# Two-layer sequence model with attention, SSM, mLSTM, gMLP and routed experts

A Trainium2 kernel in raw Bass, and a series of changes to it. Each change is traced through the code, then its result is given.

Each engine runs its own program, and every hand-over between engines is a semaphore count. Dense weights pass through a ring of 12 slots counted by `landed` and `used`, and `BankRing` hands out PSUM banks by a fixed plan in which `claim` waits for the earlier reader of the bank. The last part is a mixture of experts: router and ranks first, then a loop of `n_pairs` passes with two experts each. In a pass the tensor engine gathers tokens into `psum[4]`, projects up into `psum[5]`, projects down into `psum[6]` and `psum[7]`, and scatters `yg` through `scwT` into `psum[0]` to `psum[3]`. The scalar engine copies banks to `xg` and `yg` and takes the Tanh, while the vector engine builds `gat` and `scw`, copies `scwT` and writes `hx`.

## The inputs

The reference program's inputs, by name, type and shape:

~~~text
x: float32 [1, 256, 1024]
mem: float32 [1, 256, 1024]
norm_mix_pre: float32 [1, 1024]
norm_mix_post: float32 [1, 1024]
w_in: float32 [1, 1024, 4096]
b_gate: float32 [1, 2048]
ssm_a_re: float32 [1, 32, 64]
ssm_a_im: float32 [1, 32, 64]
ssm_log_dt: float32 [1, 32]
ssm_b_re: float32 [1, 32, 64, 16]
ssm_b_im: float32 [1, 32, 64, 16]
ssm_c_re: float32 [1, 32, 16, 64]
ssm_c_im: float32 [1, 32, 16, 64]
ssm_d: float32 [1, 512]
ssm_w_glu: float32 [1, 512, 512]
ssm_b_glu: float32 [1, 512]
w_branch_attn: float32 [1, 512, 1024]
w_branch_ssm: float32 [1, 512, 1024]
w_out: float32 [1, 1024, 1024]
norm_xa_pre: float32 [1, 1024]
norm_xa_post: float32 [1, 1024]
norm_mem: float32 [1, 1024]
xa_wq: float32 [1, 1024, 1024]
xa_wk: float32 [1, 1024, 1024]
xa_wv: float32 [1, 1024, 1024]
xa_wo: float32 [1, 1024, 1024]
norm_ffn_pre: float32 [1, 1024]
norm_ffn_post: float32 [1, 1024]
ffn_w_up: float32 [1, 1024, 5632]
ffn_conv_w: float32 [1, 3, 5632]
ffn_conv_b: float32 [1, 5632]
ffn_w_down: float32 [1, 2816, 1024]
norm1_g_2: float32 [1, 1024]
w_in_2: float32 [1, 1024, 3080]
conv_qk_2: float32 [1, 4, 1024]
b_igate_2: float32 [1, 4]
b_fgate_2: float32 [1, 4]
g_mlstm_out_2: float32 [1, 512]
g_gmlp_v_2: float32 [1, 512]
w_spatial_2: float32 [1, 8, 128, 128]
b_spatial_2: float32 [1, 8, 128]
g_gmlp_out_2: float32 [1, 512]
w_out_2: float32 [1, 1024, 1024]
norm2_g_2: float32 [1, 1024]
w_router_group_2: float32 [1, 1024, 4]
b_router_group_2: float32 [1, 4]
w_router_expert_2: float32 [1, 1024, 32]
b_router_expert_2: float32 [1, 32]
w_gate_2: float32 [1, 32, 1024, 512]
w_up_2: float32 [1, 32, 1024, 512]
w_down_2: float32 [1, 32, 512, 1024]
final_g_2: float32 [1024]
~~~

## The kernel

This version passes the check below. Parts that the changes do not touch are left out, as marked.

~~~python
from contextlib import ExitStack
import numpy as np
import concourse.bass as bass
from concourse import mybir
ALU = mybir.AluOpType
ACT = mybir.ActivationFunctionType
F32 = mybir.dt.float32
I32 = mybir.dt.int32
AX = mybir.AxisListType
P = 128
D = 1024
T = 256
KT = D // P
TT = T // P
RING = 12
UNIT = 8 * P
EPS = 1e-6
HEADS = 8
HD = 64
STILES = 16
XH = 4
FT = 22
MH = 4
GG = 8
NE = 32
EG = 8
NG = 4
CAP = 64
MAXR = T // CAP
PAIRS = NE // 2
FE = 512
TWO_PI_HI = 6.28125
TWO_PI_LO = 2 * np.pi - 6.28125
ROUND = 12582912.0
GELU_C = 0.044715
GELU_K = float(np.sqrt(2 / np.pi))
RSQRT_SEED = 0x5F3759DF
UNITS = []
# ... lines 39 to 51 left out
UNIT_AT = {key: n for n, key in enumerate(UNITS)}
DENSE = len(UNITS)
PER_EXPERT = 12
assert DENSE % RING == 0 and PER_EXPERT % RING == 0
COLS = {}
for name, width in (("mix_pre", 8), ("mix_post", 8), ("xa_pre", 8), ("xa_post", 8), ("mem", 8), ("ffn_pre", 8),
                    ("ffn_post", 8), ("norm1", 8), ("norm2", 8), ("final", 8), ("b_gate", 16), ("d", 4),
                    ("b_glu", 4), ("conv0", 44), ("conv1", 44), ("conv2", 44), ("conv_b", 44), ("qk0", 8),
                    ("qk1", 8), ("qk2", 8), ("qk3", 8), ("g_mlstm", 4), ("g_v", 4), ("g_gmlp", 4)):
    COLS[name] = sum(w for _, w in COLS.values()), width
NCOLS = sum(w for _, w in COLS.values())
NORMS = ["mix_pre", "mem", "mix_post", "xa_pre", "xa_post", "ffn_pre", "ffn_post", "norm1", "norm2", "final"]
class BankRing:
    def __init__(self, banks, plan, freed):
        self.banks, self.plan, self.freed = banks, plan, freed
        self.at = {key: n for n, (key, _) in enumerate(plan)}
    def bank(self, key):
        return self.banks[self.at[key] % len(self.banks)]
    def claim(self, pe, key):
        before = self.at[key] - len(self.banks)
        if before >= 0:
            reader = self.plan[before][1]
            pe.wait_ge(self.freed[reader], sum(r == reader for _, r in self.plan[:before + 1]))
    def read(self, key):
        reader = self.plan[self.at[key]][1]
        return self.freed[reader], sum(r == reader for _, r in self.plan[:self.at[key] + 1])
def program(nc, dram, out):
    with ExitStack() as ctx:
        def sb(name, shape, dt=F32):
            return ctx.enter_context(nc.sbuf_tensor(name, shape, dt))
        def sem(name):
            return ctx.enter_context(nc.semaphore(name))
# ... lines 84 to 93 left out
        half_ones = sb("half_ones", [P, 2])
        head_sel = sb("head_sel", [MH, MH, P])
        slots = sb("slots", [P, CAP])
        cols = sb("cols", [P, NCOLS])
# ... lines 98 to 105 left out
        def view(start, *shape, parts=P):
            n = int(np.prod(shape))
            v = arena[0:parts, start:start + n]
            if len(shape) == 1:
                return v
            names = "abcd"[:len(shape)]
            sizes = {names[i]: shape[i] for i in range(len(shape))}
            return v.rearrange(f"p ({' '.join(names)}) -> p {' '.join(names)}", **sizes)
# ... lines 114 to 144 left out
        v2 = view(0, TT, 512)
        qk2 = view(1024, 8, T)
        qraw = view(3072, 2, 2, T + 4)
        qs = view(4112, 2, 2, T)
# ... lines 149 to 156 left out
        bsp = view(13328, 4, P)
        ifr = view(13840, 10, T, parts=MH)
        gT = view(16400, TT, MH)
        decay = view(16408, 384)
        st2 = view(16792, 384)
# ... lines 162 to 164 left out
        w_if = view(19736, KT, 8)
        b_if = view(19800, 2, parts=MH)
        vsum = view(19804, 2)
        qt = view(19808, 2, 2, T)
# ... lines 169 to 183 left out
        scw = view(3600, TT, 2 * CAP)
        scwT = view(3856, T)
        xg = view(4112, 2, KT, CAP)
        ht = view(5136, 2, 4, CAP)
        hx = view(5648, 2, 4, CAP)
        yg = view(6160, D)
        cnt = view(7184, 4)
        zero = view(7200, 512)
        res = view(7712, KT, T)
        rounds = sb("rounds", [1, 1], I32)
        psum = [ctx.enter_context(nc.psum_tensor(f"psum{i}", [P, 512], F32)) for i in range(8)]
        STAT = psum[7]
# ... lines 196 to 222 left out
        qk_raw, qk_conv, qk_th, qk_ready = sem("qk_raw"), sem("qk_conv"), sem("qk_tanh"), sem("qk_ready")
        rows_done, dec_in, dec_exp, s2_done, s2_ready = (sem("rows_done"), sem("decay_in"), sem("decay_exp"),
                                                         sem("scores2_done"), sem("scores2_ready"))
        em_copied, num_done, hm_ready, hsq = sem("em_copied"), sem("num_done"), sem("hm_ready"), sem("head_squares")
# ... lines 227 to 230 left out
        rt_max, rt_exp, sel_ready, rank_done, rank_ready = (sem("router_max"), sem("router_exp"), sem("sel_ready"),
                                                            sem("rank_done"), sem("rank_ready"))
        rounds_ready, y_zeroed = sem("rounds_ready"), sem("y_zeroed")
        g_ready, gath_done, xg_ready, hid_th, hx_ready = (sem("gather_ready"), sem("gather_done"), sem("xg_ready"),
                                                          sem("expert_tanh"), sem("hx_ready"))
        yg_ready, scw_ready, scwT_done, scwT_ready, scat_done = (sem("yg_ready"), sem("scatter_ready"),
                                                                 sem("scatterT_done"), sem("scatterT_ready"),
                                                                 sem("scatter_done"))
# ... lines 239 to 248 left out
        pplan += [(("xo", i), "dve") for i in range(4)] + [(("dn", i), "dve") for i in range(4)]
        pplan += [(("v2", i), "act") for i in range(2)] + [(("qk2", i), "act") for i in range(4)]
        pplan += [(("vg", i), "act") for i in range(2)] + [(("ug", i), "act") for i in range(2)]
        pplan += [(("o2", i), "act") for i in range(2)] + [(("out2", i), "dve") for i in range(4)]
# ... lines 253 to 269 left out
        xplan += [(("if", 0), "dve"), (("gT", 0), "act")]
        for i in range(MH + 1):
            if i < MH:
                xplan += [(("rows", i), "act")]
            if i >= 1:
                xplan += [(("num", i - 1), "dve")]
            if i < MH:
                xplan += [(("s2", i), "dve")]
        xplan += [(("mix", i), "dve") for i in range(2)] + [(("hsum", 0), "dve")]
        xplan += [(("hspread", i), "dve") for i in range(4)]
# ... lines 280 to 282 left out
        def col(name, i=0):
            start = COLS[name][0] + i
            return cols[:, start:start + 1]
# ... lines 286 to 310 left out
        def _(pool):
            n = [0]
            def link(ins):
                n[0] += 1
                ins.then_inc(pool_chain, 1)
                pool.wait_ge(pool_chain, n[0])
# ... lines 317 to 335 left out
            link(pool.affine_select(out=head_sel[:], in_=head_sel[:], compare_op=ALU.is_equal, fill=0.0, base=0,
                                    pattern=[[-1, MH], [0, P]], channel_multiplier=1))
            link(pool.affine_select(out=half_ones[:, 0:1], in_=half_ones[:, 0:1], compare_op=ALU.is_gt, fill=0.0,
                                    base=64, pattern=[[0, 1]], channel_multiplier=-1))
# ... lines 340 to 348 left out
            pool.iota(slots[:], pattern=[[1, CAP]], base=0, channel_multiplier=0,
                      allow_small_or_imprecise_dtypes=True).then_inc(consts, 1)
            pool.wait_ge(used, UNIT_AT["dn", FT - 1] + 1)
            pool.dma_start(mixw, dram["mixw"]).then_inc(s_par2, 16)
# ... lines 353 to 362 left out
        def _(act):
            n = [0]
            def link(ins):
                n[0] += 1
                ins.then_inc(act_chain, 1)
                act.wait_ge(act_chain, n[0])
            def square_input(norm, src):
                if norm:
                    act.wait_ge(sums, norm)
                for i in range(4):
                    act.activation(sq[:, 2 * i:2 * i + 2], src[:, 2 * i:2 * i + 2], ACT.Square).then_inc(squares, 1)
            def square_banks(norm, key, unit):
                act.wait_ge(sums, norm)
                for i in range(4):
                    act.wait_ge(used, UNIT_AT[unit(i)] + 1)
                    act.activation(sq[:, 2 * i:2 * i + 2].rearrange("p a t -> p (a t)"), pb.bank((key, i))[:],
                                   ACT.Square).then_inc(squares, 1)
            def copy_spread(norm):
                act.wait_ge(spread, norm + 1)
                act.copy(rb[:], STAT[:, T:2 * T]).then_inc(rb_ready, 1)
            def evict(key, unit, dst, scale=None):
                act.wait_ge(used, UNIT_AT[unit] + 1)
                if scale is None:
                    act.copy(dst, pb.bank(key)[:]).then_inc(p_freed["act"], 1)
                else:
                    act.mul(dst, pb.bank(key)[:], scale).then_inc(p_freed["act"], 1)
            def two(v, i):
                return v[:, 2 * i:2 * i + 2].rearrange("p a t -> p (a t)")
# ... lines 391 to 515 left out
            act.wait_ge(gt_done, 1)
            act.copy(gT, xb.bank(("gT", 0))[:, 0:TT * MH].rearrange("p (a b) -> p a b", a=TT)
                     ).then_inc(x_freed["act"], 1)
            for i in range(4):
                act.wait_ge(used, UNIT_AT[("qk2", 2 * i + 1)] + 1)
                if i >= 2:
                    act.wait_ge(qk_ready, i - 1)
                bank = pb.bank(("qk2", i))
                act.copy(qraw[:, i % 2, :, 4:4 + T], bank[:].rearrange("p (c t) -> p c t", c=2))
                for c in range(2):
# ... lines 526 to 529 left out
            def gelu2(g, key, unit, keep, scratch):
                act.wait_ge(used, UNIT_AT[unit] + 1)
                act.copy(keep, pb.bank(key)[:])
                act.activation(scratch, pb.bank(key)[:], ACT.Square).then_inc(p_freed["act"], 1)
                act.wait_ge(gelu_in, g + 1)
                act.activation(scratch, scratch, ACT.Tanh, scale=GELU_K * GELU_C).then_inc(gelu_th, 1)
# ... lines 536 to 542 left out
            for i in range(2):
                act.wait_ge(used, UNIT_AT[("o2", 2 * i + 1)] + 1)
                act.activation(two(so, i), pb.bank(("o2", i))[:], ACT.Tanh, scale=0.5).then_inc(p_freed["act"], 1)
            for i in range(MH):
                act.wait_ge(dec_in, i + 1)
                act.activation(decay, decay, ACT.Exp, scale=-1.0).then_inc(dec_exp, 1)
                if i:
                    act.wait_ge(hm_ready, i)
                act.copy(emb, xb.bank(("rows", i))[:, T:2 * T]).then_inc(x_freed["act"], 1)
            act.wait_ge(hm_ready, MH)
            act.activation(sq[:, 0:4], hm, ACT.Square).then_inc(hsq, 1)
            act.wait_ge(gm_ready, 1)
# ... lines 555 to 558 left out
            for i in range(4):
                act.wait_ge(tr_done, i + 1)
                act.copy(xtok[:, i // 2, (i % 2) * 512:(i % 2) * 512 + 512], xb.bank(("tr", i))[:]
                         ).then_inc(x_freed["act"], 1)
            for tt in range(TT):
                act.wait_ge(rt_max, tt + 1)
                act.activation(rsm[:, tt, 8:12], lg[:, tt, 0:NG], ACT.Exp, bias=rsm[:, tt, 0:1],
                               accum_out=rsm[:, tt, 1:2]).then_inc(rt_exp, 1)
            for tt in range(TT):
                act.wait_ge(rt_max, TT + tt + 1)
                act.activation(rsm[:, tt, 4:5], rsm[:, tt, 3:4], ACT.Exp).then_inc(rt_exp, 1)
            act.wait_ge(rounds_ready, 1)
            n_pairs = act.value_load(rounds[0:1, 0:1], min_val=1, max_val=MAXR) * PAIRS
            act.wait_ge(gath_done, 1)
            act.copy(xg[:, 0].rearrange("p k c -> p (k c)"), psum[4][:]).then_inc(xg_ready, 1)
            with act.Fori(0, n_pairs) as it:
                for e in range(2):
                    act.wait_ge(used, it * (2 * PER_EXPERT) + (DENSE + PER_EXPERT * e + 8))
                    act.wait_ge(hx_ready, 2 * it + e)
                    act.activation(ht[:, 0], psum[5][:, 0:4 * CAP].rearrange("p (f c) -> p f c", f=4), ACT.Tanh,
                                   scale=0.5).then_inc(hid_th, 1)
                    act.wait_ge(gath_done, 2 * it + (2 + e))
                    act.copy(xg[:, 1 - e].rearrange("p k c -> p (k c)"), psum[4][:]).then_inc(xg_ready, 1)
                act.wait_ge(used, it * (2 * PER_EXPERT) + (DENSE + 2 * PER_EXPERT))
                act.wait_ge(scat_done, it + 1)
                for c in range(2):
                    act.copy(yg[:, c * 512:c * 512 + 512], psum[6 + c][:]).then_inc(yg_ready, 1)
            act.wait_ge(x_ready, 20)
            square_input(9, x)
        @block.vector
        def _(dve):
            n = [0]
            def link(ins):
                n[0] += 1
                ins.then_inc(dve_chain, 1)
                dve.wait_ge(dve_chain, n[0])
            def two(v, i):
                return v[:, 2 * i:2 * i + 2].rearrange("p a t -> p (a t)")
            def ts(o, a, s1, op0, s2=None, op1=None):
                if op1 is None:
                    return dve.tensor_scalar(o, a, s1, None, op0)
                return dve.tensor_scalar(o, a, s1, s2, op0, op1)
            def tt_(o, a, b, op):
                return dve.tensor_tensor(o, a, b, op)
            def stt(o, a, s1, b, op0, op1):
                return dve.scalar_tensor_tensor(out=o, in0=a, scalar=s1, in1=b, op0=op0, op1=op1)
            def rsqrt(w):
                a, y, t = ms[:, 0:w], rstd[:, 0:w], rt[:, 0:w]
                link(ts(ri[:, 0:w], a.bitcast(I32), 1, ALU.logical_shift_right))
                link(ts(y.bitcast(I32), ri[:, 0:w], -1, ALU.mult, RSQRT_SEED, ALU.add))
                for step in range(4):
                    link(tt_(t, y, y, ALU.mult))
                    link(tt_(t, t, a, ALU.mult))
                    link(ts(t, t, -0.5, ALU.mult, 1.5, ALU.add))
                    if step < 3:
                        link(tt_(y, y, t, ALU.mult))
                return tt_(y, y, t, ALU.mult)
            def norm_scale(norm):
                dve.wait_ge(sums, norm + 1)
                link(ts(ms[:, 0:TT], STAT[:, 0:TT], 1.0 / D, ALU.mult, EPS, ALU.add))
                rsqrt(TT).then_inc(scales, 1)
            def normed(norm, src, dst, done):
                dve.wait_ge(spread, norm + 1)
                for k in range(KT):
                    stt(dst[:, k], src[:, k], col(NORMS[norm], k), STAT[:, T:2 * T], ALU.mult, ALU.mult
                        ).then_inc(done, 1)
# ... lines 625 to 713 left out
            def turned(j, which):
                return rot[:, which, j].unsqueeze(1).to_broadcast([P, 2, T])
# ... lines 716 to 734 left out
            def y_out(i):
                dve.wait_ge(y_done, 4 * i + 4)
                stt(yT[:, i], uT[:, i], col("d", i), STAT[:, 0:T], ALU.mult, ALU.add).then_inc(y_freed, 1)
# ... lines 738 to 823 left out
            bank = xb.bank(("if", 0))
            ts(ifr[:, 1], bank[0:MH, T:2 * T], b_if[:, 1:2], ALU.add).then_inc(if_ready, 1)
            link(ts(ifr[:, 0], bank[0:MH, 0:T], b_if[:, 0:1], ALU.add))
            link(dve.memset(ifr[:, 9], 1.0))
            tt_(mixw, mixw, mask_le[:, 0].unsqueeze(1).to_broadcast([P, GG, P]), ALU.mult).then_inc(x_freed["dve"], 1)
# ... lines 829 to 839 left out
            for i in range(4):
                b = i % 2
                dve.wait_ge(*pb.read(("qk2", i)))
                for tap in (2, 1, 0):
                    for c in range(2):
# ... lines 845 to 849 left out
                dve.wait_ge(qk_th, i + 1)
                stt(qk2[:, 2 * i:2 * i + 2], qt[:, b], 1.0, qs[:, b], ALU.add, ALU.mult).then_inc(qk_ready, 1)
            def gelu2(g, keep, scratch):
                stt(scratch, scratch, 1.0 / GELU_C, keep, ALU.add, ALU.mult).then_inc(gelu_in, 1)
                dve.wait_ge(gelu_th, g + 1)
                link(ts(scratch, scratch, 0.5, ALU.mult, 0.5, ALU.add))
                return tt_(keep, keep, scratch, ALU.mult)
# ... lines 857 to 870 left out
            c2 = 0.25 * P ** -0.5
            for i in range(MH):
                dve.wait_ge(rows_done, i + 1)
                bank = xb.bank(("rows", i))
# ... lines 875 to 877 left out
                link(tt_(decay, decay, mask_le[:].rearrange("p a t -> p (a t)"), ALU.mult))
                dve.wait_ge(s2_done, i + 1)
                stt(st2, xb.bank(("s2", i))[:, 0:384], c2, decay, ALU.mult, ALU.mult).then_inc(x_freed["dve"], 1)
                dve.wait_ge(*xb.read(("rows", i)))
                dve.wait_ge(num_done, i + 1)
# ... lines 883 to 908 left out
                dve.wait_ge(hspread, i + 1)
                bank = xb.bank(("hspread", i))
                for c in range(2):
                    t_ = 2 * i + c
                    src, g_ = (hm[:, t_], col("g_mlstm", t_)) if t_ < 4 else (gm[:, t_ - 4], col("g_gmlp", t_ - 4))
                    ins = stt(ycat[:, t_], src, g_, bank[:, c * T:c * T + T], ALU.mult, ALU.mult)
                ins.then_inc(x_freed["dve"], 1)
            for i in range(4):
                dve.wait_ge(used, UNIT_AT[("out2", 2 * i + 1)] + 1)
                if i == 0:
                    dve.wait_ge(x_ready, done_x[0])
                tt_(two(x, i), two(x, i), pb.bank(("out2", i))[:], ALU.add).then_inc(x_ready, 1)
            norm_scale(8)
            normed(8, x, h, h_ready)
            dve.wait_ge(s_par3, 32)
            link(ts(first, slots[:, 0:EG], -1.0, ALU.mult, float(EG), ALU.add))
            link(dve.memset(rank, -1.0))
            link(dve.memset(wall, 0.0))
            link(dve.memset(scwT, 0.0))
            dve.memset(zero, 0.0).then_inc(y_zeroed, 1)
            dve.memset(yg, 0.0).then_inc(y_zeroed, 1)
            dve.wait_ge(lg_done, 1)
            bank = xb.bank(("lg", 0))
            for tt in range(TT):
                ins = tt_(lg[:, tt], bank[:, 64 * tt:64 * tt + 36], b_r, ALU.add)
            ins.then_inc(x_freed["dve"], 1)
            dve.wait_ge(*xb.read(("lg", 0)))
            def pick(values, w, where, best, tmp):
                link(dve.tensor_reduce(best, values, AX.X, ALU.max))
                link(ts(where, values, best, ALU.is_equal))
                link(tt_(where, where, first[:, 0:w], ALU.mult))
                link(dve.tensor_reduce(tmp, where, AX.X, ALU.max))
                link(ts(where, where, tmp, ALU.is_equal))
            for tt in range(TT):
                r_ = rsm[:, tt]
                pick(lg[:, tt, 0:NG], NG, gsel[:, tt], r_[:, 5:6], r_[:, 6:7])
                ts(r_[:, 0:1], r_[:, 5:6], -1.0, ALU.mult).then_inc(rt_max, 1)
            dve.wait_ge(rt_max, TT)
            for tt in range(TT):
# ... lines 948 to 981 left out
                link(ins)
            dve.tensor_reduce(cnt[:, 0:1], bank[:, 2 * NE:3 * NE], AX.X, ALU.max).then_inc(x_freed["dve"], 1)
            dve.wait_ge(*xb.read(("rank", 0)))
            link(ts(cnt[:, 1:2], cnt[:, 0:1], CAP + 0.5, ALU.is_gt, 1.0, ALU.add))
            for r in range(2, MAXR):
                link(ts(cnt[:, 2:3], cnt[:, 0:1], CAP * r + 0.5, ALU.is_gt))
                link(tt_(cnt[:, 1:2], cnt[:, 1:2], cnt[:, 2:3], ALU.add))
            dve.tensor_copy(rounds[0:1, 0:1], cnt[0:1, 1:2]).then_inc(rounds_ready, 1)
            dve.wait_ge(rounds_ready, 1)
            n_pairs = dve.value_load(rounds[0:1, 0:1], min_val=1, max_val=MAXR) * PAIRS
            def gather_matrix(buf, at):
                for tt in range(TT):
                    ins = ts(gat[:, buf, tt], slots[:], rank[:, tt, at], ALU.is_equal)
                ins.then_inc(g_ready, 1)
            gather_matrix(0, slice(0, 1))
            with dve.Fori(0, n_pairs) as it:
                dve.wait_ge(gath_done, 2 * it + 1)
                gather_matrix(1, bass.ds(2 * it + 1, 1))
                dve.wait_ge(scwT_ready, it)
                for e in range(2):
                    for tt in range(TT):
                        ins = ts(scw[:, tt, CAP * e:CAP * e + CAP], slots[:], rank[:, tt, bass.ds(2 * it + e, 1)],
                                 ALU.is_equal, wall[:, tt, bass.ds(2 * it + e, 1)], ALU.mult)
                ins.then_inc(scw_ready, 1)
                for e in range(2):
                    dve.wait_ge(hid_th, 2 * it + (e + 1))
                    gu = psum[5]
                    stt(ht[:, 1], ht[:, 0], 1.0, gu[:, 0:4 * CAP].rearrange("p (f c) -> p f c", f=4),
                        ALU.add, ALU.mult).then_inc(silu_done, 1)
                    dve.wait_ge(silu_done, 2 * it + (e + 1))
                    stt(hx[:, e], ht[:, 1], 0.5, gu[:, 4 * CAP:8 * CAP].rearrange("p (f c) -> p f c", f=4),
                        ALU.mult, ALU.mult).then_inc(hx_ready, 1)
                    dve.wait_ge(hx_ready, 2 * it + (e + 1))
                    if e == 0:
                        dve.wait_ge(scwT_done, it + 1)
                        dve.wait_ge(scat_done, it + 1)
                        dve.tensor_copy(scwT, psum[4][:, 0:T]).then_inc(scwT_ready, 1)
                        dve.wait_ge(gath_done, 2 * it + 2)
                        gather_matrix(0, bass.ds(2 * it + 2, 1))
            dve.wait_ge(moe_done, 1)
            for i in range(4):
                tt_(two(x, i), two(x, i), psum[i][:], ALU.add).then_inc(x_ready, 1)
            norm_scale(9)
            dve.wait_ge(x_ready, 20)
            normed(9, x, res, res_ready)
        @block.tensor
        def _(pe):
            def unit(key):
                k = UNIT_AT[key]
                pe.wait_ge(landed[k % RING], 16 * (k // RING + 1))
                return ring[:, k % RING]
            def mm(o, a, b, start, stop):
                return pe.matmul(o, a, b, start=start, stop=stop, skip_group_check=True)
            def norm_sums(norm):
                for k in range(KT):
                    if k % 2 == 0:
                        pe.wait_ge(squares, 4 * norm + k // 2 + 1)
                    for tt in range(TT):
                        ins = mm(STAT[:, tt:tt + 1], sq[:, k, tt * P:tt * P + P], ones[:, 0:1],
                                 k == 0 and tt == 0, k == KT - 1)
                ins.then_inc(sums, 1)
                pe.wait_ge(scales, norm + 1)
                for tt in range(TT):
                    ins = mm(STAT[:, T + tt * P:T + tt * P + P], rstd[:, tt:tt + 1].to_broadcast([P, P]), ident[:],
                             True, True)
                ins.then_inc(spread, 1)
            def cols_pair(bank, key, i, src, ready, base):
                for c in range(2):
                    w = unit((key, 2 * i + c))
                    for k in range(KT):
                        if ready is not None and i == 0 and c == 0:
                            pe.wait_ge(ready, base + k + 1)
                        ins = mm(bank[:, c * T:c * T + T], w[:, k * P:k * P + P], src[:, k], k == 0, k == KT - 1)
                    ins.then_inc(used, 1)
            def rows_part(banks, key, first_unit, n_units, src, total, k0):
                for u in range(n_units):
                    w = unit((key, first_unit + u))
                    for kk in range(2):
                        k = k0 + 2 * u + kk
                        for tt in range(TT):
                            ins = mm(banks[tt][:], src[:, k, tt * P:tt * P + P], w[:, kk * 512:kk * 512 + 512],
                                     k == 0, k == total - 1)
                    ins.then_inc(used, 1)
            def pairs(key, n, src, ready=None, base=0):
                for i in range(n):
                    pb.claim(pe, (key, i))
                    cols_pair(pb.bank((key, i)), key, i, src, ready, base)
# ... lines 1069 to 1091 left out
            def inputs_of(j):
                i, q = j // 4, j % 4
                if j == 0:
                    pe.wait_ge(s_par, 16 * 19)
                    pe.wait_ge(*pb.read(("u", 1)))
                xb.claim(pe, ("bu", j))
                for c in range(2):
                    ins = mm(xb.bank(("bu", j))[:, c * T:c * T + T], bbd[32 * q:32 * q + 32, c, i],
                             uT[32 * q:32 * q + 32, i], True, True)
                ins.then_inc(bu_done, 1)
            def outputs_of(j):
                i, q = j // 4, j % 4
                pe.wait_ge(st_ready, j + 1)
                if q == 0 and i:
                    pe.wait_ge(y_freed, i)
                for c in range(2):
                    ins = mm(STAT[32 * q:32 * q + 32, 0:T], cbd[:, c, j], st[:, j % 2, c], c == 0, c == 1)
                ins.then_inc(y_done, 1)
            for r in range(HEADS + 1):
                lo = HD * (r % 2)
                if r < HEADS:
# ... lines 1113 to 1116 left out
                    z = xb.bank(("z", r))
                    qh, kh = qT[lo:lo + HD, r // 2], kT[lo:lo + HD, r // 2]
                    mm(z[:, 0:T], kh[:, 0:P], qh, True, True)
                    mm(z[:, T:384], kh[:, P:T], qh[:, P:T], True, True).then_inc(z_done, 1)
                if r:
                    outputs_of(2 * r - 2)
# ... lines 1123 to 1125 left out
                if r:
                    xb.claim(pe, ("cum", r - 1))
                    pe.wait_ge(sp_ready, r)
                    z = xb.bank(("cum", r - 1))
                    mm(z[:, 0:T], tri[:], sp[:, 0:T], True, False)
                    mm(z[:, P:T], ones[:], sp[:, T:384], False, True)
                    mm(z[:, T:384], tri[:], sp[:, T:384], True, True).then_inc(cum_done, 1)
                if r < HEADS:
                    inputs_of(2 * r + 1)
                    filler(2 * r + 1)
                if r:
# ... lines 1137 to 1140 left out
                    o = xb.bank(("pv", hd))[lo:lo + HD]
                    mm(o[:, 0:T], v1[:, 0, HD * hd:HD * hd + HD], w1[:, 0:T], True, False)
                    mm(o[:, P:T], v1[:, 1, HD * hd:HD * hd + HD], w1[:, T:384], False, True).then_inc(pv_done, 1)
            def half_depth(bank, key, i, src):
                w = unit((key, i))
                for c in range(2):
                    for k in range(4):
                        ins = mm(bank[:, c * T:c * T + T], w[:, (4 * c + k) * P:(4 * c + k + 1) * P], src[:, k],
                                 k == 0, k == 3)
                ins.then_inc(used, 1)
# ... lines 1151 to 1221 left out
            for c in range(2):
                for k in range(KT):
                    if c == 0:
                        pe.wait_ge(h_ready, 32 + k + 1)
                    ins = mm(xb.bank(("if", 0))[0:MH, c * T:c * T + T], w_if[:, k, MH * c:MH * c + MH], h[:, k],
                             k == 0, k == KT - 1)
            ins.then_inc(if_done, 1)
# ... lines 1229 to 1233 left out
            for tt in range(TT):
                ins = pe.transpose(xb.bank(("gT", 0))[:, MH * tt:MH * tt + MH], ifr[:, 5, tt * P:tt * P + P],
                                   ident[0:MH, 0:MH])
            ins.then_inc(gt_done, 1)
            pe.wait_ge(qpad, 1)
            pairs("qk2", 4, h)
            for i in range(TT):
                pb.claim(pe, ("vg", i))
            rows_part([pb.bank(("vg", i)) for i in range(TT)], "vg", 0, 4, h, KT, 0)
            pairs("ug", 2, h)
            pairs("o2", 2, h)
            pe.wait_ge(em_ready, 1)
            pe.wait_ge(qk_ready, 4)
            for i in range(MH + 1):
                if i < MH:
                    xb.claim(pe, ("rows", i))
                    for c, row in enumerate((6, 7)):
                        ins = mm(xb.bank(("rows", i))[:, c * T:c * T + T], head_sel[:, i], ifr[:, row], True, True)
                    ins.then_inc(rows_done, 1)
                if i:
                    xb.claim(pe, ("num", i - 1))
                    pe.wait_ge(*xb.read(("s2", i - 1)))
                    o = xb.bank(("num", i - 1))
                    for c in range(2):
                        w0 = v2[:, 0, (i - 1) * P:i * P] if c == 0 else ones[:]
                        w1_ = v2[:, 1, (i - 1) * P:i * P] if c == 0 else ones[:]
                        mm(o[:, c * T:c * T + T], w0, st2[:, 0:T], True, False)
                        ins = mm(o[:, c * T + P:c * T + T], w1_, st2[:, T:384], False, True)
                    ins.then_inc(num_done, 1)
                if i < MH:
                    xb.claim(pe, ("s2", i))
                    z = xb.bank(("s2", i))
                    qh, kh = qk2[:, i], qk2[:, MH + i]
                    mm(z[:, 0:T], kh[:, 0:P], qh, True, True)
                    mm(z[:, T:384], kh[:, P:T], qh[:, P:T], True, True).then_inc(s2_done, 1)
            pe.wait_ge(vb_ready, 4)
            for i in range(2):
                xb.claim(pe, ("mix", i))
                for c in range(2):
                    for half in range(2):
                        g = 4 * i + 2 * c + half
                        for nb in range(TT):
                            ins = mm(xb.bank(("mix", i))[64 * half:64 * half + 64, c * T + nb * P:c * T + nb * P + P],
                                     gv[:, nb, 64 * g:64 * g + 64], mixw[:, g], True, True)
                ins.then_inc(mix_done, 1)
            xb.claim(pe, ("hsum", 0))
            pe.wait_ge(hsq, 2)
            o = xb.bank(("hsum", 0))
            for i in range(4):
                for tt in range(TT):
                    mm(o[:, 2 * i + tt:2 * i + tt + 1], sq[:, i, tt * P:tt * P + P], ones[:, 0:1], True, True)
            for i in range(4):
                for tt in range(TT):
                    a = 8 + 4 * i + 2 * tt
                    ins = mm(o[:, a:a + 2], sq[:, 4 + i, tt * P:tt * P + P], half_ones[:], True, True)
            ins.then_inc(hsum, 1)
            pe.wait_ge(hscale, 1)
            for i in range(4):
                xb.claim(pe, ("hspread", i))
                for c in range(2):
                    t_ = 2 * i + c
                    for tt in range(TT):
                        o = xb.bank(("hspread", i))[:, c * T + tt * P:c * T + tt * P + P]
                        if t_ < 4:
                            w = rstd[:, 2 * t_ + tt:2 * t_ + tt + 1].to_broadcast([P, P])
                            ins = mm(o, w, ident[:], True, True)
                        for half in range(2 if t_ >= 4 else 0):
                            a = 8 + 4 * (t_ - 4) + 2 * tt + half
                            ins = mm(o[64 * half:64 * half + 64], rstd[:, a:a + 1].to_broadcast([P, 64]), ident[:],
                                     True, True)
                ins.then_inc(hspread, 1)
            pe.wait_ge(*xb.read(("hspread", 3)))
            pairs("out2", 4, ycat)
            norm_sums(8)
            pe.wait_ge(h_ready, 48)
            for i in range(4):
                xb.claim(pe, ("tr", i))
                for k in range(4):
                    ins = pe.transpose(xb.bank(("tr", i))[:, k * P:k * P + P],
                                       h[:, 4 * (i % 2) + k, (i // 2) * P:(i // 2) * P + P], ident[:])
                ins.then_inc(tr_done, 1)
            xb.claim(pe, ("lg", 0))
            pe.wait_ge(s_par3, 32)
            for tt in range(TT):
                for k in range(KT):
                    ins = mm(xb.bank(("lg", 0))[:, 64 * tt:64 * tt + 36], h[:, k, tt * P:tt * P + P], w_r[:, k],
                             k == 0, k == KT - 1)
            ins.then_inc(lg_done, 1)
            pe.wait_ge(y_zeroed, 2)
            pe.wait_ge(x_ready, 16)
            for i in range(4):
                mm(psum[i][:], ident[:], zero, True, True)
            xb.claim(pe, ("rank", 0))
            pe.wait_ge(sel_ready, TT)
            o = xb.bank(("rank", 0))
            mm(o[:, 0:NE], before[:], selm[:, 0], True, True)
            mm(o[:, NE:2 * NE], before[:], selm[:, 1], True, False)
            mm(o[:, NE:2 * NE], ones[:], selm[:, 0], False, True)
            mm(o[:, 2 * NE:3 * NE], ones[:], selm[:, 0], True, False)
            mm(o[:, 2 * NE:3 * NE], ones[:], selm[:, 1], False, True).then_inc(rank_done, 1)
            pe.wait_ge(*xb.read(("tr", 3)))
            pe.wait_ge(*xb.read(("rank", 0)))
            pe.wait_ge(rounds_ready, 1)
            n_pairs = pe.value_load(rounds[0:1, 0:1], min_val=1, max_val=MAXR) * PAIRS
            def gather(buf):
                for k in range(KT):
                    for tt in range(TT):
                        ins = mm(psum[4][:, k * CAP:k * CAP + CAP], xtok[:, tt, k * P:k * P + P], gat[:, buf, tt],
                                 tt == 0, tt == 1)
                ins.then_inc(gath_done, 1)
            def scatter():
                for k in range(KT):
                    ins = mm(psum[k // 2][:, (k % 2) * T:(k % 2) * T + T], yg[:, k * P:k * P + P], scwT, False, True)
                return ins
            pe.wait_ge(g_ready, 1)
            gather(0)
            with pe.Fori(0, n_pairs) as it:
                for e in range(2):
                    if e:
                        pe.wait_ge(scw_ready, it + 1)
                        pe.wait_ge(xg_ready, 2 * it + 2)
                        for tt in range(TT):
                            ins = pe.transpose(psum[4][:, tt * P:tt * P + P], scw[:, tt], ident[:])
                        ins.then_inc(scwT_done, 1)
                    pe.wait_ge(xg_ready, 2 * it + (e + 1))
                    pe.wait_ge(hx_ready, 2 * it + e)
                    for u in range(8):
                        slot = u
                        pe.wait_ge(landed[slot], it * 32 + 16 * (DENSE // RING + e + 1))
                        for k in range(KT):
                            ins = mm(psum[5][:, u * CAP:u * CAP + CAP], ring[:, slot, k * P:k * P + P],
                                     xg[:, e, k], k == 0, k == KT - 1)
                        ins.then_inc(used, 1)
                    if e:
                        pe.wait_ge(scwT_ready, it + 1)
                    pe.wait_ge(g_ready, 2 * it + (2 + e))
                    gather(1 - e)
                    if e == 0:
                        pe.wait_ge(yg_ready, 2 * it)
                        pe.wait_ge(scwT_ready, it)
                        scatter().then_inc(scat_done, 1)
                    pe.wait_ge(hx_ready, 2 * it + (e + 1))
                    for u in range(4):
                        slot = 8 + u
                        pe.wait_ge(landed[slot], it * 32 + 16 * (DENSE // RING + e + 1))
                        for c in range(2):
                            ins = mm(psum[6 + c][CAP * e:CAP * e + CAP, :], hx[:, e, u],
                                     ring[:, slot, c * 512:c * 512 + 512], u == 0, u == 3)
                        ins.then_inc(used, 1)
            pe.wait_ge(yg_ready, 2 * n_pairs)
            scatter().then_inc(moe_done, 1)
            norm_sums(9)
def tiles_of(w):
    k, n = w.shape
    return w.reshape(k // P, P, n // P, P).transpose(2, 1, 0, 3).reshape(n // P, P, k)
def half_tiles_of(w):
    t = tiles_of(w)
    return t.reshape(-1, 2, P, 512).transpose(0, 2, 1, 3).reshape(-1, P, UNIT)
def row_tiles_of(w):
    k, n = w.shape
    return w.reshape(k // 256, 2, P, n // 512, 512).transpose(3, 0, 2, 1, 4).reshape(-1, P, UNIT)
def lay_out(a):
    win, win2 = a["w_in"][0], a["w_in_2"][0]
    parts = {
        "q": tiles_of(win[:, 0:512]), "k": tiles_of(win[:, 512:1024]), "v": row_tiles_of(win[:, 1024:1536]),
        "u": tiles_of(win[:, 1536:2048]), "gate": tiles_of(win[:, 2048:4096]),
        "xk": tiles_of(a["xa_wk"][0]), "xv": row_tiles_of(a["xa_wv"][0]), "xq": tiles_of(a["xa_wq"][0]),
        "xo": tiles_of(a["xa_wo"][0]), "glu": half_tiles_of(a["ssm_w_glu"][0]),
        "ba": half_tiles_of(a["w_branch_attn"][0]), "bs": half_tiles_of(a["w_branch_ssm"][0]),
        "out": tiles_of(a["w_out"][0]), "fg": tiles_of(a["ffn_w_up"][0][:, :FT * P]),
        "fv": tiles_of(a["ffn_w_up"][0][:, FT * P:]), "dn": a["ffn_w_down"][0].reshape(FT, P, D),
        "qk2": tiles_of(win2[:, 0:1024]), "v2": row_tiles_of(win2[:, 1024:1536]), "o2": tiles_of(win2[:, 1536:2048]),
        "ug": tiles_of(win2[:, 2056:2568]), "vg": row_tiles_of(win2[:, 2568:3080]), "out2": tiles_of(a["w_out_2"][0]),
    }
# ... lines 1408 to 1415 left out
    def column(v):
        return v.reshape(-1, P).T
    vectors = {
# ... lines 1419 to 1422 left out
        "conv1": a["ffn_conv_w"][0, 1], "conv2": a["ffn_conv_w"][0, 2], "conv_b": a["ffn_conv_b"],
        "qk0": a["conv_qk_2"][0, 0], "qk1": a["conv_qk_2"][0, 1], "qk2": a["conv_qk_2"][0, 2],
        "qk3": a["conv_qk_2"][0, 3], "g_mlstm": a["g_mlstm_out_2"], "g_v": a["g_gmlp_v_2"],
        "g_gmlp": a["g_gmlp_out_2"],
    }
    def states(v):
        return v.reshape(STILES, P).T
# ... lines 1430 to 1448 left out
def kernel(**inputs):
    import concourse.bacc as bacc
    from concourse.bass_utils import run_bass_kernel_spmd
    laid = {k: np.ascontiguousarray(v) for k, v in lay_out({k: np.asarray(v) for k, v in inputs.items()}).items()}
    nc = bacc.Bacc("TRN2", target_bir_lowering=False, num_devices=1)
    dram = {k: nc.dram_tensor(f"in_{k}", v.shape, mybir.dt.from_np(v.dtype), kind="ExternalInput").ap()
            for k, v in laid.items()}
    out = nc.dram_tensor("out_y", (P, KT, T), F32, kind="ExternalOutput").ap()
    program(nc, dram, out)
    got = run_bass_kernel_spmd(nc, [{f"in_{k}": v for k, v in laid.items()}], core_ids=[0]).results[0]["out_y"]
    return got.reshape(P, KT, T).transpose(2, 1, 0).reshape(1, T, D)
~~~

## The check

Each version is built for the chip and then run in the instruction-level simulator with its race detector on. The run must end, and the outputs must be finite and agree with the reference within bounds. A version can fail by a data race (a PSUM bank conflict among them), a semaphore race, a deadlock, NaN or inf, wrong values, a read of memory that it has not written, or a refusal by the build. The simulator fills memory that was never written with NaN and refuses most reads of bytes that still belong to an earlier tile.

## Change 1, to the kernel above

~~~diff
--- before.py
+++ after.py
@@ -1319,7 +1319,7 @@
                     ins = mm(xb.bank(("lg", 0))[:, 64 * tt:64 * tt + 36], h[:, k, tt * P:tt * P + P], w_r[:, k],
                              k == 0, k == KT - 1)
             ins.then_inc(lg_done, 1)
-            pe.wait_ge(y_zeroed, 2)
+            pe.wait_ge(y_zeroed, 1)
             pe.wait_ge(x_ready, 16)
             for i in range(4):
                 mm(psum[i][:], ident[:], zero, True, True)
~~~

The tensor engine now waits for a count of 1 instead of 2 on `y_zeroed` before the matmuls that read `zero`. Two things are to be checked: whether the first count on `y_zeroed` can come only from the memset of `zero`, and whether the first `scatter()` reads `yg` only after the memset of `yg` has finished.

`y_zeroed` has two increments: `dve.memset(zero, 0.0).then_inc(y_zeroed, 1)` and, on the next line, `dve.memset(yg, 0.0).then_inc(y_zeroed, 1)`. The Trainium skill, page "PSUM — Partial Sum Buffer", states that the vector engine's queue is strict FIFO and that an increment attached to an engine instruction fires on its completion. Both memsets run through the same pipeline, `zero` first, so count 1 is the memset of `zero`. The four matmuls behind the wait read only `ident` and `zero`, and need nothing from the second memset.

The first `scatter()` runs at `it` = 0, where `pe.wait_ge(yg_ready, 2 * it)` asks for 0 and orders nothing. Ahead of the loop stands `pe.wait_ge(rounds_ready, 1)`. Its only increment is on `dve.tensor_copy(rounds[0:1, 0:1], cnt[0:1, 1:2])`, which the vector engine issues behind the memset of `yg`, with the router's instructions and the `link` waits of `pick` between them. When the tensor engine passes that wait, `yg` has been cleared.

Verdict: it passes the check.

Result: the version passed the check.

## Change 2, on top of change 1

~~~diff
--- before.py
+++ after.py
@@ -574,7 +574,7 @@
             with act.Fori(0, n_pairs) as it:
                 for e in range(2):
                     act.wait_ge(used, it * (2 * PER_EXPERT) + (DENSE + PER_EXPERT * e + 8))
-                    act.wait_ge(hx_ready, 2 * it + e)
+                    act.wait_ge(hx_ready, 2 * it + (e + 1))
                     act.activation(ht[:, 0], psum[5][:, 0:4 * CAP].rearrange("p (f c) -> p f c", f=4), ACT.Tanh,
                                    scale=0.5).then_inc(hid_th, 1)
                     act.wait_ge(gath_done, 2 * it + (2 + e))
@@ -924,9 +924,11 @@
             link(ts(first, slots[:, 0:EG], -1.0, ALU.mult, float(EG), ALU.add))
             link(dve.memset(rank, -1.0))
             link(dve.memset(wall, 0.0))
-            link(dve.memset(scwT, 0.0))
             dve.memset(zero, 0.0).then_inc(y_zeroed, 1)
-            dve.memset(yg, 0.0).then_inc(y_zeroed, 1)
+            dve.memset(scwT, 0.0).then_inc(scwT_ready, 1)
+            for c in range(2):
+                dve.memset(yg[:, c * 512:c * 512 + 512], 0.0).then_inc(yg_ready, 1)
+            dve.memset(hx, 0.0).then_inc(hx_ready, 1)
             dve.wait_ge(lg_done, 1)
             bank = xb.bank(("lg", 0))
             for tt in range(TT):
@@ -997,7 +999,7 @@
             with dve.Fori(0, n_pairs) as it:
                 dve.wait_ge(gath_done, 2 * it + 1)
                 gather_matrix(1, bass.ds(2 * it + 1, 1))
-                dve.wait_ge(scwT_ready, it)
+                dve.wait_ge(scwT_ready, it + 1)
                 for e in range(2):
                     for tt in range(TT):
                         ins = ts(scw[:, tt, CAP * e:CAP * e + CAP], slots[:], rank[:, tt, bass.ds(2 * it + e, 1)],
@@ -1011,7 +1013,7 @@
                     dve.wait_ge(silu_done, 2 * it + (e + 1))
                     stt(hx[:, e], ht[:, 1], 0.5, gu[:, 4 * CAP:8 * CAP].rearrange("p (f c) -> p f c", f=4),
                         ALU.mult, ALU.mult).then_inc(hx_ready, 1)
-                    dve.wait_ge(hx_ready, 2 * it + (e + 1))
+                    dve.wait_ge(hx_ready, 2 * it + (e + 2))
                     if e == 0:
                         dve.wait_ge(scwT_done, it + 1)
                         dve.wait_ge(scat_done, it + 1)
@@ -1356,7 +1358,7 @@
                             ins = pe.transpose(psum[4][:, tt * P:tt * P + P], scw[:, tt], ident[:])
                         ins.then_inc(scwT_done, 1)
                     pe.wait_ge(xg_ready, 2 * it + (e + 1))
-                    pe.wait_ge(hx_ready, 2 * it + e)
+                    pe.wait_ge(hx_ready, 2 * it + (e + 1))
                     for u in range(8):
                         slot = u
                         pe.wait_ge(landed[slot], it * 32 + 16 * (DENSE // RING + e + 1))
@@ -1365,7 +1367,7 @@
                                      xg[:, e, k], k == 0, k == KT - 1)
                         ins.then_inc(used, 1)
                     if e:
-                        pe.wait_ge(scwT_ready, it + 1)
+                        pe.wait_ge(scwT_ready, it + 2)
                     pe.wait_ge(g_ready, 2 * it + (2 + e))
                     gather(1 - e)
                     if e == 0:
~~~

The start-up memsets of `scwT`, `yg` and `hx` now count on `scwT_ready`, `yg_ready` and `hx_ready`, and several waits on these semaphores rise by the added counts. Two things are to be checked: whether the wait on `yg_ready` before each `scatter()` covers the latest copies into `yg`, and whether the wait on `hx_ready` before the down-projection covers the current expert's write of `hx[:, e]`.

`yg_ready` now starts with two counts, one for each half that `dve.memset(yg[:, c * 512:c * 512 + 512], 0.0)` clears. The scalar engine's copies for pair 0 are counts 3 and 4. At `it` = 1, `pe.wait_ge(yg_ready, 2 * it)` names 2, which the memsets alone meet, and `2 * n_pairs` after the loop is two short as well. From the second pass on this wait does not cover the latest copies.

`dve.memset(hx, 0.0).then_inc(hx_ready, 1)` is count 1, so the first expert's write of `hx[:, 0]` is count 2. Before its down-projection the tensor engine waits for `2 * it + (e + 1)`, which is 1 and was already met by the equal wait before `psum[5]`. The write still needs the Tanh, `hid_th` and two vector instructions. The tensor engine goes from `scatter()` to the matmuls on `hx[:, e, u]` with only that already met wait and `landed` between, and `landed` counts weights.

The read of `hx[:, 0]` is unordered with its write. This is pass 0, one pass before the `yg` fault, so it is met first.

Verdict: it fails with a data race.

Result: the version failed with a data race.

~~~text
RaceCondition: Single-core race (core 0)
READ(arena) without proper synchronization with prior op WRITE(arena) which is DVE instruction #1053, but this READ is only synchronized with DVE instructions through #1047.
Prior Instruction I-3068 : DVE TensorScalarPtr wait:S[silu_done]>=R[DVE_tmp_3005] out=[dt.float32@arena_set+5648:[[31136, 128], [1, 256]]] in=[dt.float32@arena_set+5392:[[31136, 128], [1, 256]], 0.5, dt.float32@psum5_set+256:[[512, 128], [1, 256]]] op0=AluOpType.mult reverse0=False op1=AluOpType.mult reverse1=False apply_transpose=False is_tensor_scalar_addr=False is_scalar_tensor_tensor=True is_tensor_tensor_scan=False negate_second_output=False  update:S[hx_ready]++1
[cut]
~~~

## Change 3, on top of change 1

~~~diff
--- before.py
+++ after.py
@@ -574,7 +574,7 @@
             with act.Fori(0, n_pairs) as it:
                 for e in range(2):
                     act.wait_ge(used, it * (2 * PER_EXPERT) + (DENSE + PER_EXPERT * e + 8))
-                    act.wait_ge(hx_ready, 2 * it + e)
+                    act.wait_ge(hx_ready, 2 * it + (e + 1))
                     act.activation(ht[:, 0], psum[5][:, 0:4 * CAP].rearrange("p (f c) -> p f c", f=4), ACT.Tanh,
                                    scale=0.5).then_inc(hid_th, 1)
                     act.wait_ge(gath_done, 2 * it + (2 + e))
@@ -924,9 +924,11 @@
             link(ts(first, slots[:, 0:EG], -1.0, ALU.mult, float(EG), ALU.add))
             link(dve.memset(rank, -1.0))
             link(dve.memset(wall, 0.0))
-            link(dve.memset(scwT, 0.0))
             dve.memset(zero, 0.0).then_inc(y_zeroed, 1)
-            dve.memset(yg, 0.0).then_inc(y_zeroed, 1)
+            dve.memset(scwT, 0.0).then_inc(scwT_ready, 1)
+            for c in range(2):
+                dve.memset(yg[:, c * 512:c * 512 + 512], 0.0).then_inc(yg_ready, 1)
+            dve.memset(hx, 0.0).then_inc(hx_ready, 1)
             dve.wait_ge(lg_done, 1)
             bank = xb.bank(("lg", 0))
             for tt in range(TT):
@@ -997,7 +999,7 @@
             with dve.Fori(0, n_pairs) as it:
                 dve.wait_ge(gath_done, 2 * it + 1)
                 gather_matrix(1, bass.ds(2 * it + 1, 1))
-                dve.wait_ge(scwT_ready, it)
+                dve.wait_ge(scwT_ready, it + 1)
                 for e in range(2):
                     for tt in range(TT):
                         ins = ts(scw[:, tt, CAP * e:CAP * e + CAP], slots[:], rank[:, tt, bass.ds(2 * it + e, 1)],
@@ -1011,7 +1013,7 @@
                     dve.wait_ge(silu_done, 2 * it + (e + 1))
                     stt(hx[:, e], ht[:, 1], 0.5, gu[:, 4 * CAP:8 * CAP].rearrange("p (f c) -> p f c", f=4),
                         ALU.mult, ALU.mult).then_inc(hx_ready, 1)
-                    dve.wait_ge(hx_ready, 2 * it + (e + 1))
+                    dve.wait_ge(hx_ready, 2 * it + (e + 2))
                     if e == 0:
                         dve.wait_ge(scwT_done, it + 1)
                         dve.wait_ge(scat_done, it + 1)
@@ -1356,7 +1358,7 @@
                             ins = pe.transpose(psum[4][:, tt * P:tt * P + P], scw[:, tt], ident[:])
                         ins.then_inc(scwT_done, 1)
                     pe.wait_ge(xg_ready, 2 * it + (e + 1))
-                    pe.wait_ge(hx_ready, 2 * it + e)
+                    pe.wait_ge(hx_ready, 2 * it + (e + 1))
                     for u in range(8):
                         slot = u
                         pe.wait_ge(landed[slot], it * 32 + 16 * (DENSE // RING + e + 1))
@@ -1365,14 +1367,14 @@
                                      xg[:, e, k], k == 0, k == KT - 1)
                         ins.then_inc(used, 1)
                     if e:
-                        pe.wait_ge(scwT_ready, it + 1)
+                        pe.wait_ge(scwT_ready, it + 2)
                     pe.wait_ge(g_ready, 2 * it + (2 + e))
                     gather(1 - e)
                     if e == 0:
-                        pe.wait_ge(yg_ready, 2 * it)
-                        pe.wait_ge(scwT_ready, it)
+                        pe.wait_ge(yg_ready, 2 * it + 2)
+                        pe.wait_ge(scwT_ready, it + 1)
                         scatter().then_inc(scat_done, 1)
-                    pe.wait_ge(hx_ready, 2 * it + (e + 1))
+                    pe.wait_ge(hx_ready, 2 * it + (e + 2))
                     for u in range(4):
                         slot = 8 + u
                         pe.wait_ge(landed[slot], it * 32 + 16 * (DENSE // RING + e + 1))
@@ -1380,7 +1382,7 @@
                             ins = mm(psum[6 + c][CAP * e:CAP * e + CAP, :], hx[:, e, u],
                                      ring[:, slot, c * 512:c * 512 + 512], u == 0, u == 3)
                         ins.then_inc(used, 1)
-            pe.wait_ge(yg_ready, 2 * n_pairs)
+            pe.wait_ge(yg_ready, 2 * n_pairs + 2)
             scatter().then_inc(moe_done, 1)
             norm_sums(9)
 def tiles_of(w):
~~~

The start-up memsets of `scwT`, `yg` and a newly cleared `hx` now count on `scwT_ready`, `yg_ready` and `hx_ready`, and waits on these three semaphores rise accordingly. Two things are to be checked: whether every wait on them names the count of the write it needs, and whether the memset of `hx` comes after the last use of earlier data in those `arena` columns.

The memsets give `scwT_ready` 1, `yg_ready` 2 and `hx_ready` 1; each pass adds 1, 2 and 2. The write of `hx[:, e]` is count `2 * it + (e + 2)`, named by the down-projection. `2 * it + (e + 1)`, before the Tanh and before `psum[5]`, is the previous expert's, or the memset for the first expert. The pass's copy into `scwT` is `it + 2`, named before `gather(0)`; `it + 1`, before `scw` is written and before `scatter()`, is the previous pass's, or the memset in pass 0. Copies into `yg` end at `2 * it + 2` before pass `it` and at `2 * n_pairs + 2` after the loop. `y_zeroed` keeps one count, and 1 is awaited. Every wait names its write.

`hx` takes columns 5648 to 6159, between `ht` and `yg`. Its memset stands behind `normed(8, x, h, h_ready)`, which waits for 9 on `spread`. `norm_sums(8)` gives that after `pairs("out2", 4, ycat)`, and by the Trainium skill, page "TensorE: Matmul & The Clock Gate", matmuls complete in program order. The tensor engine had also waited for `hsq` 2, the scalar engine's squares. The vector engine's own uses are earlier on its queue than its count 9 on `scales`, which the tensor engine waited for before it gave 9 on `spread`. Nothing live is cleared.

Verdict: it passes the check.

Result: the version passed the check.

## Change 4, on top of change 3

~~~diff
--- before.py
+++ after.py
@@ -1367,7 +1367,7 @@
                                      xg[:, e, k], k == 0, k == KT - 1)
                         ins.then_inc(used, 1)
                     if e:
-                        pe.wait_ge(scwT_ready, it + 2)
+                        pe.wait_ge(scwT_ready, it + 1)
                     pe.wait_ge(g_ready, 2 * it + (2 + e))
                     gather(1 - e)
                     if e == 0:
~~~

Before the second `gather` of each iteration, the tensor engine now waits for `it + 1` instead of `it + 2` on `scwT_ready`. Two things are to be checked: whether `gather(0)` overwrites `psum[4]` only after the vector engine's `tensor_copy` into `scwT` has read it, and whether the `scatter()` after the loop reads `scwT` only after the last such copy.

With the memset as count 1, the copy into `scwT` of pass `it` is count `it + 2`, so the wait now names the previous pass's copy, or the memset in pass 0. The next line, `pe.wait_ge(g_ready, 2 * it + (2 + e))`, names `2 * it + 3` for `e` = 1. `g_ready` gets 1 before the loop and two per pass, so that number belongs to `gather_matrix(0, bass.ds(2 * it + 2, 1))`. The vector engine issues it behind `dve.tensor_copy(scwT, psum[4][:, 0:T]).then_inc(scwT_ready, 1)`. `gather_matrix` is two instructions and counts on the second, so the count stands behind the copy on that in-order queue. The copy has read `psum[4]` when `gather(0)` is released.

After the loop, `scatter()` itself waits only on `yg_ready`. In the last pass, though, the tensor engine passed `g_ready` at `2 * n_pairs + 1` and, for the down-projection of `e` = 1, `hx_ready` at `2 * n_pairs + 1`. Both counts come from vector instructions issued behind the last copy, so `scwT` is complete when it is read.

Verdict: it passes the check.

Result: the version passed the check.

## Change 5, on top of change 3

~~~diff
--- before.py
+++ after.py
@@ -1358,7 +1358,7 @@
                             ins = pe.transpose(psum[4][:, tt * P:tt * P + P], scw[:, tt], ident[:])
                         ins.then_inc(scwT_done, 1)
                     pe.wait_ge(xg_ready, 2 * it + (e + 1))
-                    pe.wait_ge(hx_ready, 2 * it + (e + 1))
+                    pe.wait_ge(hx_ready, 2 * it + e)
                     for u in range(8):
                         slot = u
                         pe.wait_ge(landed[slot], it * 32 + 16 * (DENSE // RING + e + 1))
~~~

The tensor engine's wait on `hx_ready` before the eight units that write `psum[5]` drops from `2 * it + (e + 1)` to `2 * it + e`. Two things are to be checked: whether every read of `psum[5]` for the previous expert ends before these matmuls overwrite it, and whether the first expert's writes to `psum[5]` need no ordering from the memset of `hx`.

Three instructions read `psum[5]` for an expert. The Tanh reads the first 256 columns and counts `hid_th`. `stt(ht[:, 1], ...)` waits for that count and reads the same columns. `stt(hx[:, e], ...)` waits for `silu_done`, reads the other 256 columns and counts `hx_ready`. Number the experts m = 2 * it + e: with the memset as count 1, expert m's write of `hx` is count m + 2. The lowered wait names m, which from m = 2 on is the write of expert m - 2. But the tensor engine has already issued the down-projection of expert m - 1, behind `pe.wait_ge(hx_ready, 2 * it + (e + 2))`, which for that expert is m + 1, its own `hx` write. That write is the last of the three readers, so all have ended.

For the first expert the wait names 0. The memset of `hx` writes columns 5648 to 6159, while these matmuls read `ring` and `xg[:, 0]`, columns 4112 to 4623, and write `psum[5]`; no byte is shared. The router's bank reads are closed ahead of the loop by `pe.wait_ge(*xb.read(("tr", 3)))` and `pe.wait_ge(*xb.read(("rank", 0)))`. The down-projection, which does read `hx`, still waits for 2.

Verdict: it passes the check.

Result: the version passed the check.

## Change 6, on top of change 3

~~~diff
--- before.py
+++ after.py
@@ -999,7 +999,7 @@
             with dve.Fori(0, n_pairs) as it:
                 dve.wait_ge(gath_done, 2 * it + 1)
                 gather_matrix(1, bass.ds(2 * it + 1, 1))
-                dve.wait_ge(scwT_ready, it + 1)
+                dve.wait_ge(scwT_ready, it)
                 for e in range(2):
                     for tt in range(TT):
                         ins = ts(scw[:, tt, CAP * e:CAP * e + CAP], slots[:], rank[:, tt, bass.ds(2 * it + e, 1)],
~~~

The vector engine's wait on `scwT_ready` before it writes `scw` drops from `it + 1` to `it`. Two things are to be checked: whether the previous iteration's transposes have finished reading `scw` before it is rewritten, and whether the first `tensor_copy` into `scwT` is ordered after the memset of `scwT`.

`scw` is read by `pe.transpose(psum[4][:, tt * P:tt * P + P], scw[:, tt], ident[:])`, two transposes per pass, and the second counts `scwT_done`. The transposes of pass `it - 1` bring it to `it`. In that pass the vector engine itself waited with `dve.wait_ge(scwT_done, it + 1)`, there equal to `it`, before its `tensor_copy`. The writes of `scw` in pass `it` stand behind that wait in the same program. The tensor engine finishes in program order, so the count covers both transposes. In pass 0 no transpose has read `scw` yet.

The memset of `scwT` is count 1 on `scwT_ready`. At `it` = 0 the tensor engine waits with `pe.wait_ge(scwT_ready, it + 1)`, which is 1, before the `scatter()` that counts `scat_done` 1. The vector engine waits with `dve.wait_ge(scat_done, it + 1)`, also 1, directly before `dve.tensor_copy(scwT, psum[4][:, 0:T])`. That copy cannot have supplied count 1 itself, because it stands behind the scatter. The order is memset, scatter, copy, without the lowered wait.

Verdict: it passes the check.

Result: the version passed the check.
